# A change to a kernel

A Trainium2 kernel in raw Bass. Each change is traced through the code before it is run; then its result is given, and at the end why.

## The inputs

From the reference program:

~~~python
D_MODEL = 1024
BATCH = 1
SEQ = 512
DEPTH = 1
DEC_BATCH = 8
DEC_SEQ = 4
PAST_LEN = 4096
PAGE_SIZE = 128
MIX_WIDTH = D_MODEL
GROUP_W = MIX_WIDTH // 4
D_FF = 2816
NORM_EPS = 1e-6
A_CONV = 3
A_COLS = 3 * GROUP_W
B_CONV = 31
B_LN_EPS = 1e-5
B_COLS = 2 * GROUP_W
C_HEAD = 64
C_HEADS = GROUP_W // C_HEAD
C_DECAY_LORA = 32
C_A_LORA = 32
C_V_LORA = 16
C_G_LORA = 64
C_GN_EPS = 64e-5
C_COLS = 3 * GROUP_W + C_DECAY_LORA + C_A_LORA + C_G_LORA
POOL_WINDOWS = (2, 4, 8, 16)
POOL_GROUPS = len(POOL_WINDOWS)
POOL_GW = GROUP_W // POOL_GROUPS
POOL_BUF = max(POOL_WINDOWS) - 1
D_COLS = GROUP_W
IN_COLS = A_COLS + B_COLS + C_COLS + D_COLS
kernel_name = 'hymba_style_conv_rwkv7_pool_macaron_decoder_step'
~~~

The reference program's inputs, by name, type and shape:

~~~text
x_prompt: float32 [1, 512, 1024]
x_sample: float32 [8, 4, 1024]
state_conv_a: float32 [1, 8, 2, 256]
state_conv_b: float32 [1, 8, 30, 256]
state_shift_c: float32 [1, 8, 896]
state_wkv_c: float32 [1, 8, 4, 64, 64]
state_pool_d: float32 [1, 8, 15, 256]
ffn1_pre_g: float32 [1, 1024]
ffn1_post_g: float32 [1, 1024]
ffn1_w_gate: float32 [1, 1024, 2816]
ffn1_w_up: float32 [1, 1024, 2816]
ffn1_w_down: float32 [1, 2816, 1024]
mix_pre_g: float32 [1, 1024]
mix_post_g: float32 [1, 1024]
w_in: float32 [1, 1024, 2432]
w_out: float32 [1, 1024, 1024]
a_conv_w: float32 [1, 3, 256]
b_conv_w: float32 [1, 31, 256]
b_conv_b: float32 [1, 256]
b_ln_g: float32 [1, 256]
b_ln_b: float32 [1, 256]
c_mu: float32 [1, 896]
c_w0: float32 [1, 256]
c_w2: float32 [1, 32, 256]
c_a0: float32 [1, 256]
c_a2: float32 [1, 32, 256]
c_g2: float32 [1, 64, 256]
c_v0: float32 [0, 256]
c_v1: float32 [0, 256, 16]
c_v2: float32 [0, 16, 256]
c_k_k: float32 [1, 256]
c_k_a: float32 [1, 256]
c_r_k: float32 [1, 4, 64]
c_ln_g: float32 [1, 256]
c_ln_b: float32 [1, 256]
d_w: float32 [1, 4, 64, 64]
d_scale: float32 [1, 256]
ffn2_pre_g: float32 [1, 1024]
ffn2_post_g: float32 [1, 1024]
ffn2_w_gate: float32 [1, 1024, 2816]
ffn2_w_up: float32 [1, 1024, 2816]
ffn2_w_down: float32 [1, 2816, 1024]
~~~

## The kernel

This version passes the check below. Parts that the changes do not touch are left out, as marked.

~~~python
import numpy as np
from contextlib import ExitStack
import concourse.bass as bass
from concourse import mybir
F32 = mybir.dt.float32
F32R = mybir.dt.float32r
ALU = mybir.AluOpType
ACT = mybir.ActivationFunctionType
MUL, ADD, SUB = ALU.mult, ALU.add, ALU.subtract
P = 128
D = 1024
KD = D // P
# ... lines 13 to 21 left out
C = 64
# ... lines 23 to 41 left out
for _name, _k in (("ident", P), ("ones", P), ("hb", P), ("mask", C + P), ("lev", 6 * C), ("scan", N), ("cnt", 32),
# ... lines 43 to 53 left out
def constants():
    c = np.zeros((P, NCON), np.float32)
    s, t = np.arange(P)[:, None], np.arange(P)[None, :]
    c[:, CCOL["ident"]:][:, :P] = s == t
# ... lines 58 to 61 left out
    for n, b in enumerate(LEVELS):
        r, q = s % C, t[:, :C]
        near = (r // (2 * b) == q // (2 * b)) & (r // b != q // b)
        c[:, CCOL["lev"] + n * C:][:, :C] = near & (r < q if n == 0 else r > q) | (r == q)
# ... lines 66 to 81 left out
def program(nc, a, o):
    with ExitStack() as ctx:
        sems = {}
        def S(name):
            if name not in sems:
                sems[name] = ctx.enter_context(nc.semaphore(name))
            return sems[name]
# ... lines 89 to 155 left out
        nib = at("wkv", "nib", [2, 2, C])
# ... lines 157 to 161 left out
        tt_ = at("wkv", "tt", [2, 2, 2, C])
        tf = at("wkv", "tf", [2, 2, C])
        xx = at("wkv", "xx", [2, 2, C])
# ... lines 165 to 191 left out
        ps = ctx.enter_context(nc.psum_tensor("ps", [P, 8, 512], F32))
        def pair(n):
            return ps[:, 2 * n:2 * n + 2, 0:H]
        def C_(name, n=P, k=0, rows=P):
            return con[0:rows, CCOL[name] + k:CCOL[name] + k + n]
        def par_(name, k):
            return par[:, PCOL[name] + k:PCOL[name] + k + 1]
        ident, ones, hb = C_("ident"), C_("ones"), C_("hb")
# ... lines 200 to 211 left out
        def split_hi(act, u0, i, s, k, skip=0):
# ... lines 213 to 215 left out
            act.activation(wh[:, s % 4, 0:k, :], raw[:, s % RAW, 0:k, :], ACT.Copy
# ... lines 217 to 225 left out
        def product(pe, out, s, order, right_h, right_l, before=None, opens=True, closes=True, parts=(0, 1)):
# ... lines 227 to 245 left out
        def spread_root_pe(pe):
            pe.wait_ge(S("n_rec"), 1)
            for t in range(6):
                k, j = divmod(t, 3)
                wide = P if j < 2 else H - 2 * P
                last = pe.matmul(ps[:, 6 + k, P * j:P * j + wide], st[:, 2, t:t + 1].to_broadcast([P, P]),
                                 ident[:, P - wide:P], start=True, stop=True)
            last.then_inc(S("n_spread"), 1)
        def root_act(act):
            act.wait_ge(S("n_first"), 1)
            act.activation(st[:, 1, 0:6], st2[:, 0, 0:6], ACT.Sqrt, scale=1.0 / D, bias=C_("eps", 1)).then_inc(S("n_root"), 1)
        def rb_act(act):
            act.wait_ge(S("n_spread"), 1)
            act.activation(halves(rb[:]), pair(3), ACT.Copy).then_inc(S("n_rb"), 1)
# ... lines 260 to 278 left out
        def half_spread_pe(pe, n, h, second):
            pe.wait_ge(S("n_rec"), mark(n, h, second) + 1)
            src = st2[:, 3] if second else st[:, 2]
            for j in range(3):
                wide = P if j < 2 else H - 2 * P
                last = pe.matmul(ps[:, 4 + 2 * second + h, P * j:P * j + wide],
                                 src[:, 3 * h + j:3 * h + j + 1].to_broadcast([P, P]), ident[:, P - wide:P], start=True, stop=True)
            last.then_inc(S("n_spread"), 1)
        def half_root_act(act, n, h, second):
            if second:
                act.wait_ge(S("h_square"), 10 * (n // 2) + 5 * h + 5)
                act.activation(st2[:, 2, trio(h)], st2[:, 0, trio(h)], ACT.Sqrt, scale=1.0 / D, bias=C_("eps", 1)).then_inc(S("n_root"), 1)
            elif n == 3:
                act.wait_ge(S("n_sum"), mark(n, h) + 1)
                act.activation(st[:, 1, trio(h)], ps[:, h, 0:3], ACT.Sqrt, scale=1.0 / D, bias=C_("eps", 1)).then_inc(S("n_root"), 1)
# ... lines 294 to 296 left out
        def half_rb_act(act, n, h, second):
            act.wait_ge(S("n_spread"), mark(n, h, second) + 1)
            act.activation((rb if second else rbp)[:, part_of(h)], ps[:, 4 + 2 * second + h, 0:H], ACT.Copy,
# ... lines 300 to 385 left out
        def first_act(act):
            for k in range(KD):
                act.wait_ge(S(f"in_x{k}"), 16)
                act.activation(xh[:, k], x[:, k], ACT.Copy, scale=par_("g0", k)).then_inc(S("n_xh"), 1)
# ... lines 390 to 402 left out
        def high_act(act, n, h, k):
            c = part_of(h)
            act.wait_ge(S("h_x_new"), row(n, h, k) + 1 - KD)
            act.activation(xh[:, k, c], x[:, k, c], ACT.Copy, scale=par_(f"g{n + 1}", k)).then_inc(S("n_xh"), 1)
# ... lines 407 to 756 left out
        def steps(t, at_, pad):
            return t[..., at_:at_ + NB * (pad + NT)].rearrange("p (b c) -> p b c", c=pad + NT)[:, :, pad:]
        def comp(t):
            return t.rearrange("p (b c) -> p b c", c=NT)
        def pieces(dst, m, at_, pad):
            src = pair(in_pair(m))
            return ((dst[:, pad:pad + H], src[:, 0], rb[:, 0:H]), (dst[:, pad + H:pad + NP_], src[:, 1, 0:HP], rb[:, H:NP_]),
                    (steps(dst, at_, pad), comp(src[:, 1, HP:H]), comp(rb[:, NP_:N])))
# ... lines 765 to 806 left out
            z1 = zb[:, p, k:k + NP_]
            z2 = zb[:, p, 542:].rearrange("p (b c) -> p b c", c=34)[:, :, k:k + NT]
            y1, y2 = yb[:, p, 0:NP_], comp(yb[:, p, DT])
            if k == 0:
                eng.tensor_scalar(y1, z1, w, par_("bb", p), MUL, ADD)
                return eng.tensor_scalar(y2, z2, w, par_("bb", p), MUL, ADD)
            eng.scalar_tensor_tensor(y1, z1, w, y1, MUL, ADD)
            return eng.scalar_tensor_tensor(y2, z2, w, y2, MUL, ADD)
        def mixer_pool(pool):
            pool.wait_ge(S("in_sta"), 16)
            pool.wait_ge(S("n_rb"), 5)
            pool.wait_ge(S("h_x_new"), 2 * KD)
            z = lambda name, k, c: stap[:, SCOL[name]:SCOL[name] + 2 * NB * c].rearrange("p (i b c) -> p i b c", i=2, c=c)[:, k]
            pool.memset(pc[:, :, 0:1], 0.0)
            pool.tensor_copy(pc[:, :, 513:].rearrange("p i (b c) -> p i b c", c=5)[:, :, :, 0],
                             stap[:, 0:7 * NB].rearrange("p (i b) -> p i b", b=NB)).then_inc(S("pads"), 1)
            pool.memset(ub[:, :, 0:2], 0.0)
            pool.memset(zb[:, :, 0:30], 0.0)
            for i in range(2):
                pool.tensor_copy(ub[:, i, 514:].rearrange("p (b c) -> p b c", c=6)[:, :, 0:2], z("u", i, 2))
                last = pool.tensor_copy(zb[:, i, 542:].rearrange("p (b c) -> p b c", c=34)[:, :, 0:30], z("z", i, 30))
            last.then_inc(S("pads"), 1)
            in_out(pool, V1)
            s3 = so[:, 0:7 * (1 + NB)].rearrange("p (i c) -> p i c", i=7)
            pool.tensor_copy(s3[:, :, 0:1], pc[:, :, 512:513])
            pool.tensor_copy(s3[:, :, 1:], pc[:, :, 513:].rearrange("p i (b c) -> p i b c", c=5)[:, :, :, 4]).then_inc(S("so"), 1)
            pool.wait_ge(S("xm"), 7)
            pool.wait_ge(S("so"), 1)
            pool.memset(db[:, :, 0:15], 0.0)
            for i in range(2):
                last = pool.tensor_copy(db[:, i, 527:].rearrange("p (b c) -> p b c", c=19)[:, :, 0:15], z("d", i, 15))
            last.then_inc(S("pads"), 1)
            in_out(pool, DD1)
            pool.wait_ge(S("lora"), 6)
            pool.wait_ge(S("pads"), 3)
            pool.tensor_tensor(d1[:, :, 1:], db[:, :, 1:], db[:, :, :-1], ADD).then_inc(S("pool_d"), 1)
            pool.wait_ge(S("pool_d"), 1)
            pool.tensor_tensor(d2[:, :, 3:], d1[:, :, 3:], d1[:, :, 1:-2], ADD).then_inc(S("pool_d"), 1)
            pool.wait_ge(S("pool_d"), 2)
            pool.tensor_tensor(d1[:, 1, 7:], d2[:, 1, 7:], d2[:, 1, 3:-4], ADD).then_inc(S("pool_d"), 1)
            pool.wait_ge(S("pool_d"), 3)
            pool.tensor_tensor(d2[64:P, 1, 15:], d1[64:P, 1, 15:], d1[64:P, 1, 7:-8], ADD).then_inc(S("pool_d"), 1)
            do = Chain(pool, "pool_steps")
            pool.wait_ge(S("pool_d"), 4)
            pool.wait_ge(S("fac"), 2)
            pool.wait_ge(S("out_d"), OUT_D * 16)
            pool.wait_ge(S("out_a"), OUT_A * 16)
            in_out(pool, NIN - 1)
            do(pool.memset(sst[:], 0.0))
            pool.sem_inc(S("c_zero"), 1)
            for t in range(4):
                wkv_pool(pool, t, do)
        NSTAGE = 13
        HOPS = {0: "in0", 1: "u0", 2: "s0", 3: "in1", 4: "u1", 5: "s1", 6: "y"}
        BESIDE = {(0, 2): "q0", (0, 3): "q1", (0, 5): "q2", (0, 6): "q3", (0, 8): "q4", (0, 10): "q5", (0, 12): "q6",
                  (1, 1): "q7", (1, 3): "q8", (1, 5): "q9", (1, 7): "w2", (1, 9): "x0", (1, 11): "x1",
                  (2, 1): "w3", (2, 3): "y0", (2, 5): "y1", (2, 7): "y2", (2, 9): "y3",
                  (3, 11): "b_mean", (3, 12): "b_var"}
        RING = []
        for t in range(4):
            for s in range(NSTAGE):
                RING.append(("r", t, s))
                step = BESIDE.get((t, s), "none")
                if step[0] in "qx":
                    RING.append((step[0], int(step[1:])))
                if step in ("b_mean", "b_var"):
                    RING.append(("b", 0 if step == "b_mean" else 1))
        RING += [("spare",), ("b", 2)]
        def place(name):
            return RING.index(name)
        def bank(name, p):
            return ps[:, 2 * (place(name) % 2) + p]
        def left(pe, name, p):
            if name[0] == "r":
                pe.wait_ge(S(f"r{name[2]}"), 2 * name[1] + p + 1)
            elif name[0] == "q":
                pe.wait_ge(S(f"q{name[1]}"), p + 1)
            elif name[0] == "x":
                pe.wait_ge(S("q10"), name[1] + 1)
            else:
# ... lines 887 to 893 stand in the diff
        def freed_all(pe, k):
            for name in RING[-4:]:
                if place(name) % 2 == k and name[0] != "spare":
                    for p in range(2):
                        left(pe, name, p)
        def wait_job(eng, t, s, p):
            eng.wait_ge(S("job"), (t * NSTAGE + s) * 2 + p + 1)
        hp = [slice(0, 64), slice(64, P)]
        HC = "p (h c) -> p h c"
        def span(t, c):
            return slice(P * t + C * c, P * t + C * c + C)
        def keys(of, rows, p, t, c):
            return of[p][rows, 2 * P * t + P * c:2 * P * t + P * c + P]
        def rows(c):
            return hp[1 - c]
        def cols(c):
            return slice(C * (1 - c), C * (1 - c) + C)
        def wkv_pe(pe, t, s):
            tok_ = slice(P * t, P * t + P)
            def job(p):
                freed(pe, ("r", t, s), p)
                return bank(("r", t, s), p)
            for p in range(2):
                if s == 0:
                    b = job(p)
                    for c in range(2):
                        pe.transpose(b[:, P * c:P * c + P], keys(hk, slice(0, P), p, t, c), ident)
                    last = pe.transpose(b[:, 2 * P:3 * P], v[:, p, tok_], ident)
# ... lines 922 to 948 stand in the diff
                b = [job(h) for h in range(2)]
                for p in range(2):
                    for c in range(2):
                        at_ = (2 * p + 1 - c) * P
                        for h in range(2):
                            last = pe.matmul(b[h][:, at_:at_ + P].rearrange("p (a n) -> p a n", a=2), keys(sk, hp[h], p, t, c),
                                             ar[hp[h], p, :, span(t, c)], start=True, stop=True)
                last.then_inc(S("job"), 2)
            if s == 4:
                if t >= 2:
                    pe.wait_ge(S("c_u"), 2 * (t - 2) + 2)
                for p in range(2):
                    pe.wait_ge(S("ak"), 2 * t + 2)
                    pe.wait_ge(S("r0"), 2 * t + p + 1)
                    for h in range(2):
                        k = P * p + C * h
                        for c in range(2):
                            last = pe.matmul(ps[rows(c), 4 + t % 2, k:k + C], akb[hp[c], p, h], bv[hp[c], t % 2, p, 2, C * h:C * h + C],
                                             start=k == 0, stop=t == 0, skip_group_check=True)
                if t == 0:
                    last.then_inc(S("c_injob"), 1)
        def chain_pe(pe, t, hop):
            if hop == "none":
                return
            k = t % 2
            if hop in ("in0", "in1"):
                c = int(hop[2])
                ch = 2 * t + c
                if ch:
                    pe.wait_ge(S("c_s"), ch)
                    for p in range(2):
                        last = pe.matmul(ps[rows(c), 4 + k, P * p:P * p + P], ar[:, p, 0, span(t, c)], sst[:, (ch - 1) % 2, p],
                                         start=False, stop=True, skip_group_check=True)
                    last.then_inc(S("c_injob"), 1)
                    pe.wait_ge(S("dg"), 2 * t + c)
                    for p in range(2):
                        pe.matmul(ps[:, 6, P * p:P * p + P], dg[:, p, c], sst[:, (ch - 1) % 2, p], start=p == 0, stop=False,
                                  skip_group_check=True)
                if c == 1:
                    out_pe(pe, t, 0)
            elif hop in ("u0", "u1"):
                c = int(hop[1])
                pe.wait_ge(S("c_in"), 2 * t + c + 1)
                for p in range(2):
                    pe.wait_ge(S("r12"), 2 * t + p + 1)
                    for h in range(2):
                        q = P * p + C * h
                        last = pe.matmul(ps[rows(c), 4 + k, 256 + q:256 + q + C], tf[rows(c), p, h],
                                         rhs[rows(c), p, C * h:C * h + C], start=True, stop=True)
                last.then_inc(S("c_ujob"), 1)
            elif hop in ("s0", "s1"):
                c = int(hop[1])
                ch = 2 * t + c
                pe.wait_ge(S("uv"), t + 1)
                pe.wait_ge(S("c_u"), ch + 1)
                for p in range(2):
                    last = pe.matmul(ps[:, 6, P * p:P * p + P], bv[:, k, p, c], uv[:, k, p, c], start=ch == 0 and p == 0, stop=True,
                                     skip_group_check=True)
                last.then_inc(S("c_sjob"), 1)
            else:
                out_pe(pe, t, 1)
        def out_pe(pe, t, c):
            ch, k = 2 * t + c, t % 2
            if c == 0 and t:
                pe.wait_ge(S("y_out"), t)
            if c == 0:
                pe.wait_ge(S("r1"), 2 * t + 2)
            for p in range(2):
                own = slice(P * p + C * c, P * p + C * c + C)
                if ch:
                    pe.matmul(ps[:, 7, own], sst[:, (ch - 1) % 2, p], ar[:, p, 1, span(t, c)], start=p + c == 0, stop=False,
                              skip_group_check=True)
                for h in range(2):
                    last = pe.matmul(ps[hp[h], 7, own], uv[:, k, p, c, C * h:C * h + C], rbk[:, k, p, h, cols(c)],
                                     start=ch == 0 and p == 0, stop=True, skip_group_check=True)
            if c == 1:
                last.then_inc(S("c_yjob"), 1)
        def wkv_act(act, t, s):
            def done(p):
                wait_job(act, t, s, p)
                return bank(("r", t, s), p)
# ... lines 1030 to 1041 stand in the diff
            two = "p (a b) -> p a b"
            if hop in ("in0", "in1"):
                c = int(hop[2])
                act.wait_ge(S("c_injob"), 2 * t + c + 1)
                act.activation(rhs[rows(c)], ps[rows(c), 4 + k, 0:256].rearrange(two, a=2), ACT.Copy).then_inc(S("c_in"), 1)
            if hop in ("u0", "u1"):
                c = int(hop[1])
                act.wait_ge(S("c_ujob"), 2 * t + c + 1)
                act.activation(uv[rows(c), k, :, c], ps[rows(c), 4 + k, 256:512].rearrange(two, a=2), ACT.Copy).then_inc(S("c_u"), 1)
            if hop in ("s0", "s1"):
                ch = 2 * t + int(hop[1])
                act.wait_ge(S("c_sjob"), ch + 1)
                act.wait_ge(S("c_zero"), 1)
                for h in range(2):
                    dst = sst[hp[h], ch % 2, :, C * h:C * h + C] if ch < NC_ - 1 else sfin[hp[h]]
                    last = act.activation(dst, ps[hp[h], 6, 0:256].rearrange(two, a=2)[:, :, C * h:C * h + C], ACT.Copy)
                last.then_inc(S("c_s"), 1)
            if hop == "y":
                act.wait_ge(S("c_yjob"), t + 1)
                act.activation(yc[:, :, P * t:P * t + P], ps[:, 7, 0:256].rearrange(two, a=2), ACT.Copy).then_inc(S("y_out"), 1)
        def wkv_pool(pool, t, do):
            for s in range(NSTAGE):
                if s == 0:
                    pool.wait_ge(S("r0"), 2 * t + 2)
                    do(pool.tensor_copy(uv[0:64, t % 2, :, 0], bv[0:64, t % 2, :, 2]))
                    do(pool.tensor_copy(uv[64:P, t % 2, :, 1], bv[64:P, t % 2, :, 2]))
                    pool.sem_inc(S("uv"), 1)
                q_pool(pool, BESIDE.get((t, s), "none"), do)
            for c in range(2):
                if t or c:
                    if t:
                        pool.wait_ge(S("c_s"), 2 * t)
                    for p in range(2):
                        do(pool.tensor_scalar(dg[:, p, c], ident, pend[:, p, 2 * t + c:2 * t + c + 1], None, MUL))
                    pool.sem_inc(S("dg"), 1)
        def wkv_dve(dve, t, s, fill):
            def done(p):
                wait_job(dve, t, s, p)
                return bank(("r", t, s), p)
            if s == 1:
                quads = "p (i c w k) -> p i c w k"
                ick = "p i (c k) -> p i c k"
                def part(h):
                    return done(h).rearrange(quads, i=2, c=2, w=2)
                def own(c, kind):
                    two = ps[hp[c if kind == "b" else 1 - c], 2 * (place(("r", t, 1)) % 2):2 * (place(("r", t, 1)) % 2) + 2]
                    return two.rearrange("p h (i c w k) -> p h i c w k", i=2, c=2, w=2)[:, :, :, c, 0]
                hik = "p i h k -> p h i k"
                strict = C_("mask", C).unsqueeze(1).unsqueeze(1)
                upto = C_("mask", P, C).rearrange(HC, h=2).unsqueeze(1).to_broadcast([P, 2, 2, C])
                wait_job(dve, t, s, 1)
                for c in range(2):
                    dve.tensor_tensor(nib[hp[c]].rearrange(hik), own(c, "b"), strict[hp[c]].to_broadcast([64, 2, 2, C]), MUL).then_inc(S("near"), 1)
                four = "p i h k -> p (i h) k"
                dve.wait_ge(S("near"), 2 * t + 2)
                dve.tensor_tensor(nib[:].rearrange(four), nib[:].rearrange(four), C_("idc", C).unsqueeze(1).to_broadcast([P, 4, C]), ADD
                                  ).then_inc(S("unit"), 1)
                dve.wait_ge(S("unit"), t + 1)
                dve.tensor_tensor(tt_[:, :, 1], nib[:], C_("lev", C).unsqueeze(1).unsqueeze(1).to_broadcast([P, 2, 2, C]), MUL).then_inc(S("tt1"), 1)
                for c in range(2):
                    r = hp[1 - c]
                    dve.tensor_tensor(akb[r].rearrange(hik), own(c, "k"), strict[r].to_broadcast([64, 2, 2, C]), MUL).then_inc(S("ak"), 1)
                for h in range(2):
                    dve.tensor_tensor(rbk[:, t % 2, :, h].rearrange(ick, c=2), part(h)[:, :, :, 1], upto, MUL).then_inc(S("r1"), 1)
# ... lines 1106 to 1114 stand in the diff
        def wait_q(eng, s, p):
            eng.wait_ge(S("q_job"), 2 * s + p + 1)
        def sample(of, p, k):
            return of[p][:, 2 * NP_ + NS * k:2 * NP_ + NS * k + NS]
        def q_pe(pe, step):
            hp = [slice(0, 64), slice(64, P)]
            def job(s, p):
                freed(pe, ("q", s), p)
                return bank(("q", s), p)
            for p in range(2):
                if step == "q0":
                    b = job(0, p)
                    for k, src in enumerate((v[:, p, DT], sample(hk, p, 0))):
                        pe.transpose(b[0:NS, P * k:P * k + P], src, ident)
                    for k, src in enumerate((v[:, p, DT], sample(hk, p, 1))):
                        last = pe.matmul(b[NS:2 * NS, P * k:P * k + P], src, ident, start=True, stop=True)
                    last.then_inc(S("q_job"), 1)
                if step in ("q1", "q2"):
                    h = int(step[1]) - 1
                    b = job(1 + h, p)
                    for k in range(2):
                        last = pe.matmul(b[0:NS, 64 * k:64 * k + 64].rearrange("p (a b) -> p a b", a=2), sample(sk, p, k)[hp[h]],
                                         ar[hp[h], p, :, DT], start=True, stop=True)
                    last.then_inc(S("q_job"), 1)
                if step == "q3":
                    b = job(3, p)
                    pe.wait_ge(S("in_s0"), 16)
                    for h in range(2):
                        for n in range(NB):
                            own = slice(NP_ + NT * n, NP_ + NT * n + NT)
                            last = pe.matmul(b[hp[h], 0:2 * NS].rearrange("p (k t) -> p k t", k=2)[:, :, NT * n:NT * n + NT],
                                             s0t[hp[h], p, n], ar[hp[h], p, :, own], start=True, stop=True)
                    last.then_inc(S("q_job"), 1)
                if step == "q4":
                    b = job(4, p)
                    pe.wait_ge(S("q_lev"), p + 1)
                    for h in range(2):
                        last = pe.matmul(b[0:NS, NS * h:NS * h + NS], qnlv[0:NS, 0, p, h], ident[0:NS, 0:NS], start=True, stop=True)
                    last.then_inc(S("q_job"), 1)
                if step == "q5":
                    b = job(5, p)
                    pe.wait_ge(S("q4"), p + 1)
                    for h in range(2):
                        last = pe.matmul(b[0:NS, NS * h:NS * h + NS], qnlv[0:NS, 1, p, h], qtt[0:NS, p, 0, h], start=True, stop=True)
                    last.then_inc(S("q_job"), 1)
                if step == "q6":
                    b = job(6, p)
                    pe.wait_ge(S("q5"), p + 1)
                    for h in range(2):
                        last = pe.matmul(b[0:NS, NS * h:NS * h + NS], qxx[0:NS, p, h], qtt[0:NS, p, 1, h], start=True, stop=True)
                    last.then_inc(S("q_job"), 1)
                if step == "q7":
                    b = job(7, p)
                    pe.wait_ge(S("q3"), p + 1)
                    pe.wait_ge(S("q2"), p + 1)
                    pe.wait_ge(S("q0"), p + 1)
                    pe.matmul(b[0:NS, 0:P], qs0[:, p, 0], ident, start=True, stop=False)
                    for h in range(2):
                        last = pe.matmul(b[0:NS, C * h:C * h + C], qakr[0:NS, p, h, 0], qbkv[0:NS, p, 0, C * h:C * h + C],
                                         start=False, stop=h == 1)
                    last.then_inc(S("q_job"), 1)
                if step == "q8":
                    b = job(8, p)
                    pe.wait_ge(S("q7"), p + 1)
                    for h in range(2):
                        last = pe.matmul(b[0:NS, C * h:C * h + C], qtt[0:NS, p, 1, h], qrhs[0:NS, p, C * h:C * h + C],
                                         start=True, stop=True)
                    last.then_inc(S("q_job"), 1)
                if step == "q9":
                    b = job(9, p)
                    pe.wait_ge(S("q8"), p + 1)
                    for h in range(2):
                        out = b[hp[h], 0:NS]
                        pe.matmul(out, qtu[0:NS, p, C * h:C * h + C], qnrb[0:NS, p, h, 1], start=True, stop=False)
                        last = pe.matmul(out, qbkv[0:NS, p, 0, C * h:C * h + C], qakr[0:NS, p, h, 1], start=False, stop=True)
                    last.then_inc(S("q_job"), 1)
            if step[0] == "x":
                p = int(step[1])
                freed(pe, ("x", p), p)
                b = bank(("x", p), p)
                for h in range(2):
                    pe.wait_ge(S("ex"), 2 * p + h + 1)
                    last = pe.matmul(b[hp[h], 0:NB * C], qbkv[0:2 * NS, p, 1, C * h:C * h + C], ex[2 * p + h][0:2 * NS],
                                     start=True, stop=True)
                last.then_inc(S("q_job"), 1)
            if step == "b_mean":
# ... lines 1201 to 1205 left out
                for p in range(2):
                    for n in range(2):
                        last = pe.matmul(bank(("b", 0), n)[:, 0:H], ones, yb[:, p, n * H:n * H + H], start=p == 0, stop=p == 1)
                last.then_inc(S("b_mean"), 1)
            if step == "b_var":
# ... lines 1211 to 1213 left out
                for t in range(5):
                    for p in range(2):
                        last = pe.matmul(bank(("b", 1), 0)[:, t:t + 1], tmp2[:, p, tok(t)], ones[:, 0:1], start=p == 0, stop=p == 1)
                last.then_inc(S("b_sum"), 1)
            if step == "b_root":
# ... lines 1219 to 1221 left out
                for t in range(4):
                    pe.matmul(bank(("b", 2), 0)[:, tok(t)], st[:, 2, t:t + 1].to_broadcast([P, P]), ident, start=True, stop=True)
                pe.matmul(bank(("b", 2), 1)[:, 0:NS], st[:, 2, 4:5].to_broadcast([P, P]), ident[:, P - NS:P], start=True, stop=True
                          ).then_inc(S("b_spread"), 1)
        def q_act(act, step):
# ... lines 1227 to 1238 left out
            for p in range(2):
                if step == "q0":
                    wait_q(act, 0, p)
                    act.activation(qbkv[0:2 * NS, p], bank(("q", 0), p)[0:2 * NS, 0:2 * P].rearrange("p (k c) -> p k c", k=2), ACT.Copy
                                   ).then_inc(S("q0"), 1)
                if step == "q3":
                    wait_q(act, 3, p)
                    act.activation(qs0[:, p], bank(("q", 3), p)[:, 0:2 * NS].rearrange("p (k t) -> p k t", k=2), ACT.Copy).then_inc(S("q3"), 1)
                if step == "q5":
                    wait_q(act, 5, p)
                    act.activation(qxx[0:NS, p], bank(("q", 5), p)[0:NS, 0:2 * NS].rearrange(TWO, h=2), ACT.Copy).then_inc(S("q5"), 1)
                if step == "q7":
                    wait_q(act, 7, p)
                    act.activation(qrhs[0:NS, p], bank(("q", 7), p)[0:NS, 0:P], ACT.Copy).then_inc(S("q7"), 1)
                if step == "q8":
                    wait_q(act, 8, p)
                    act.activation(qtu[0:NS, p], bank(("q", 8), p)[0:NS, 0:P], ACT.Copy).then_inc(S("q8"), 1)
# ... lines 1256 to 1258 left out
            if step == "b_var":
                act.wait_ge(S("b_sum"), 1)
                act.activation(st[:, 1, 0:5], bank(("b", 1), 0)[:, 0:5], ACT.Sqrt, scale=1.0 / G, bias=C_("eps", 1, 1)).then_inc(S("b_dev"), 1)
        def spread_samples(pool, n, rows, src):
            sel = con[rows, CCOL["bsel"]:CCOL["bsel"] + 8].unsqueeze(2).to_broadcast([NS, NB, C])
            return pool.tensor_tensor(ex[n][rows].rearrange("p (b c) -> p b c", c=C), src.unsqueeze(1).to_broadcast([NS, NB, C]), sel, MUL)
# ... lines 1265 to 1276 left out
        def q_dve(dve, step):
# ... lines 1278 to 1281 left out
            for p in range(2):
                if step in ("q1", "q2"):
                    h = int(step[1]) - 1
                    wait_q(dve, 1 + h, p)
                    mask = C_("smask", 64, rows=NS).rearrange("p (k c) -> p k c", k=2)
                    for w in range(2):
                        last = dve.tensor_tensor(qnak[0:NS, p, h, w], bank(("q", 1 + h), p)[0:NS, 64 * w:64 * w + 64].rearrange(
                            "p (k c) -> p k c", k=2), mask, MUL)
                    last.then_inc(S(step), 1)
                if step == "q2":
                    dve.wait_ge(S("q2"), p + 1)
                    for k in range(2):
                        last = dve.tensor_tensor(qnlv[0:NS, k, p], qnrb[0:NS, p, :, 0],
                                                 C_("slev", NS, k * NS, NS).unsqueeze(1).to_broadcast([NS, 2, NS]), MUL)
                    last.then_inc(S("q_lev"), 1)
                if step == "q4":
                    wait_q(dve, 4, p)
                    idb = C_("ident", NS, rows=NS).unsqueeze(1).to_broadcast([NS, 2, NS])
                    dve.tensor_tensor(qtt[0:NS, p, 1], qnlv[0:NS, 0, p], idb, ADD)
                    dve.tensor_tensor(qtt[0:NS, p, 0], bank(("q", 4), p)[0:NS, 0:2 * NS].rearrange(TWO, h=2), idb, ADD).then_inc(S("q4"), 1)
                if step == "q6":
                    wait_q(dve, 6, p)
                    dve.wait_ge(S("q4"), p + 1)
                    dve.tensor_tensor(qtt[0:NS, p, 1], bank(("q", 6), p)[0:NS, 0:2 * NS].rearrange(TWO, h=2), qtt[0:NS, p, 1], ADD
                                      ).then_inc(S("q6"), 1)
                if step == "q9":
                    wait_q(dve, 9, p)
                    dve.wait_ge(S("q3"), p + 1)
                    dve.tensor_tensor(yc[:, p, DT], bank(("q", 9), p)[:, 0:NS], qs0[:, p, 1], ADD).then_inc(S("q9"), 1)
                if step == ("x0", "x1")[p]:
                    wait_q(dve, 10, p)
                    for n in range(NB):
                        last = dve.scalar_tensor_tensor(s0t[:, p, n], s0t[:, p, n], pend[:, p, NC_ + n:NC_ + n + 1],
                                                        bank(("x", p), p)[:, C * n:C * n + C], MUL, ADD)
                    last.then_inc(S("q10"), 1)
            if step == "b_root":
                dve.wait_ge(S("b_spread"), 1)
                for p in range(2):
                    g = par_("bg", p)
                    dve.scalar_tensor_tensor(yb[:, p, 0:NP_], bank(("b", 2), 0), g, yb[:, p, 0:NP_], MUL, MUL)
                    dve.scalar_tensor_tensor(yb[:, p, DT], bank(("b", 2), 1)[:, 0:NS], g, yb[:, p, DT], MUL, MUL).then_inc(S("b_norm"), 1)
# ... lines 1323 to 1331 left out
        def split_y_hi(act, n):
            act.activation(xh[:, Y_ORDER[n]], y32[Y_ORDER[n]], ACT.Copy).then_inc(S("y_hi"), 1)
# ... lines 1334 to 1440 left out
        def spread_pe(pe, big, small, p):
            for t in range(5):
                out, right = (ps[:, big, tok(t)], ident) if t < 4 else (ps[:, small, 0:NS], ident[:, P - NS:P])
                for h in range(2):
                    c = (p * 5 + t) * 2 + h
                    last = pe.matmul(out[C * h:C * h + C], st[:, 2, c:c + 1].to_broadcast([P, C]), right, start=True, stop=True)
            return last
        def mixer_act(act):
            for m in range(3, NIN + 2):
# ... lines 1450 to 1454 left out
                if m == 19:
                    for p in range(2):
                        act.wait_ge(S("d_map"), p + 1)
                        act.activation(halves(yd[:, p]), pair(2 + p), ACT.Copy, scale=par_("ds", p)).then_inc(S("d_out_y"), 1)
# ... lines 1459 to 1470 left out
                if m == 7:
                    for p in range(2):
                        act.wait_ge(S("lora"), 4 + p + 1)
                        act.activation(halves(gg[:, p]), pair(2 + p), ACT.Copy).then_inc(S("lora_out"), 1)
# ... lines 1475 to 1505 left out
            act.activation(st[:, 1, 0:20], ps[:, 4, 0:20], ACT.Sqrt, scale=1.0 / C, bias=C_("eps", 1, 2)).then_inc(S("c_root"), 1)
# ... lines 1507 to 1519 left out
        def mixer_dve(dve):
# ... lines 1521 to 1591 left out
            for m in range(2, NIN + 2):
# ... lines 1593 to 1627 left out
                if m == 7:
                    for p in range(2):
                        dve.wait_ge(S("lora_out"), p + 1)
                        do(dve.tensor_tensor_scan(ll[:, p], C_("scan", N), bt[:, p], 0.0, MUL, ADD))
                        dve.tensor_tensor(bt[:, p], ll[:, p], bt[:, p], SUB)
                        l1, l2 = ll[:, p, 0:NP_].rearrange("p (k c) -> p k c", c=C), comp(ll[:, p, DT])
                        dve.tensor_tensor(kh[:, p, 0:NP_].rearrange("p (k c) -> p k c", c=C),
                                          l1[:, :, C - 1:C].to_broadcast([P, NC_, C]), l1, SUB)
                        dve.tensor_tensor(comp(kh[:, p, DT]), l2[:, :, NT - 1:NT].to_broadcast([P, NB, NT]), l2, SUB
# ... lines 1637 to 1856 left out
~~~

## The check

Each version is built for the chip and then run in the instruction-level simulator with its race detector on. The run must end, and the outputs must be finite and agree with the reference within bounds. A version can fail by a data race, a semaphore race, a deadlock, NaN or inf, wrong values, a read of memory that it has not written, or a refusal by the build. The simulator fills memory that was never written with NaN and refuses most reads of bytes that still belong to an earlier tile.

## Change 1, to the kernel above

~~~diff
--- before.py
+++ after.py
@@ -887,7 +887,8 @@
                 pe.wait_ge(S(("b_cen", "b_dev", "b_norm")[name[1]]), (2, 1, 2)[name[1]])
         def freed(pe, name, p):
             n = place(name) - 2
-            while n >= 0 and (RING[n][0] == "spare" or RING[n][0] == "x" and RING[n][1] != p):
+            while n >= 0 and (RING[n][0] == "spare" or RING[n][0] == "x" and RING[n][1] != p
+                              or RING[n][0] == "r" and RING[n][2] >= 2 and p):
                 n -= 2
             if n >= 0:
                 left(pe, RING[n], p)
@@ -922,27 +923,32 @@
                 elif s == 1:
                     continue
                 elif s == 2:
-                    b = job(p)
-                    pe.wait_ge(S("tt1"), t + 1)
+                    if p == 0:
+                        b = job(0)
+                        pe.wait_ge(S("tt1"), t + 1)
                     for h in range(2):
                         for c in range(2):
-                            last = pe.matmul(b[hp[c], C * h:C * h + C], tt_[hp[c], p, 1, h], ident[hp[c], C * c:C * c + C],
+                            last = pe.matmul(b[hp[c], P * p + C * h:P * p + C * h + C], tt_[hp[c], p, 1, h], ident[hp[c], C * c:C * c + C],
                                              start=True, stop=True)
                 elif s % 2:
-                    pe.wait_ge(S(f"r{s - 1}"), 2 * t + p + 1)
-                    b = job(p)
+                    if p == 0:
+                        pe.wait_ge(S(f"r{s - 1}"), 2 * t + 2)
+                        b = job(0)
                     for h in range(2):
                         for c in range(2):
-                            last = pe.matmul(b[hp[c], C * h:C * h + C], nib[hp[c], p, h], tt_[hp[c], p, 0, h], start=True, stop=True)
+                            last = pe.matmul(b[hp[c], P * p + C * h:P * p + C * h + C], nib[hp[c], p, h], tt_[hp[c], p, 0, h],
+                                             start=True, stop=True)
                 else:
-                    pe.wait_ge(S(f"r{s - 1}"), 2 * t + p + 1)
-                    b = job(p)
+                    if p == 0:
+                        pe.wait_ge(S(f"r{s - 1}"), 2 * t + 2)
+                        b = job(0)
                     for h in range(2):
+                        at_ = 2 * P * p + C * h
                         if s < 12:
                             for c in range(2):
-                                pe.matmul(b[hp[c], C * h:C * h + C], tt_[hp[c], p, 1, h], xx[hp[c], p, h], start=True, stop=True)
+                                pe.matmul(b[hp[c], at_:at_ + C], tt_[hp[c], p, 1, h], xx[hp[c], p, h], start=True, stop=True)
                         for c in range(2):
-                            last = pe.matmul(b[hp[c], P + C * h:P + C * h + C], xx[hp[c], p, h], tt_[hp[c], p, 1, h],
+                            last = pe.matmul(b[hp[c], P + at_:P + at_ + C], xx[hp[c], p, h], tt_[hp[c], p, 1, h],
                                              start=True, stop=True)
                 last.then_inc(S("job"), 1)
             if s == 1:
@@ -1030,12 +1036,17 @@
             for p in range(2):
                 if s == 0:
                     act.activation(bv[:, t % 2, p].rearrange("p a b -> p (a b)"), done(p)[:, 0:3 * P], ACT.Copy).then_inc(S("r0"), 1)
-                if s == 2:
-                    act.activation(tt_[:, p, 0], done(p)[:, 0:P].rearrange(HC, h=2), ACT.Copy).then_inc(S("r2"), 1)
-                if s in (4, 6, 8, 10):
-                    act.activation(tt_[:, p].rearrange("p k h c -> p (k h c)"), done(p)[:, 0:2 * P], ACT.Copy).then_inc(S(f"r{s}"), 1)
-                if s == 12:
-                    act.activation(tf[:, p], done(p)[:, P:2 * P].rearrange(HC, h=2), ACT.Copy).then_inc(S("r12"), 1)
+            if s >= 2 and s % 2 == 0:
+                wait_job(act, t, s, 1)
+                both = bank(("r", t, s), 0)
+            if s == 2:
+                act.activation(tt_[:, :, 0].rearrange("p i h c -> p i (h c)"), both[:, 0:2 * P].rearrange("p (i n) -> p i n", i=2), ACT.Copy
+                               ).then_inc(S("r2"), 2)
+            if s in (4, 6, 8, 10):
+                act.activation(tt_[:].rearrange("p i k h c -> p (i k h c)"), both, ACT.Copy).then_inc(S(f"r{s}"), 2)
+            if s == 12:
+                act.activation(tf[:].rearrange("p i h c -> p i (h c)"), both.rearrange("p (i k n) -> p i k n", i=2, k=2)[:, :, 1], ACT.Copy
+                               ).then_inc(S("r12"), 2)
         yc = ar[:, :, 0, :]
         def chain_act(act, t, hop):
             k = t % 2
@@ -1106,9 +1117,9 @@
                 fill(2 if t else 3)
             elif s % 2:
                 l = s // 2
-                for p in range(2):
-                    dve.tensor_tensor(xx[:, p], done(p)[:, 0:P].rearrange(HC, h=2),
-                                      C_("lev", C, l * C).unsqueeze(1).to_broadcast([P, 2, C]), MUL).then_inc(S(f"r{s}"), 1)
+                wait_job(dve, t, s, 1)
+                dve.tensor_tensor(xx[:].rearrange("p i h c -> p (i h) c"), bank(("r", t, s), 0)[:, 0:2 * P].rearrange("p (a c) -> p a c", a=4),
+                                  C_("lev", C, l * C).unsqueeze(1).to_broadcast([P, 4, C]), MUL).then_inc(S(f"r{s}"), 2)
                 fill(2 if t else 3)
         DT = slice(NP_, N)
         TWO = "p (h c) -> p h c"
~~~

### Trace

1. The diff, in order.
 - `freed`: for p=1 the backward walk also skips ring entries `("r", t, s>=2)`.
 - `wkv_pe` s=2: both p write bank 0 of the pair, at columns `P*p + C*h`. `job(0)` and the `tt1` wait occur once.
 - `wkv_pe` odd s>=3: same columns, one wait `r{s-1} >= 2t+2`.
 - `wkv_pe` even s>=4: columns `2P*p + C*h`, and `P +` that.
 - `wkv_act`: one merged copy per even stage into `tt_` or `tf`, each with `then_inc(..., 2)`.
 - `wkv_dve`: one merged `xx` multiply per odd stage, inc 2.

2. Ring places. t=0 gives r0..r2 = 0,1,2, q0=3, r3=4, q1=5, r4=6, r5=7, q2=8, r6=9, q3=10, r7=11, r8=12, q4=13, r9=14, r10=15, q5=16, r11=17, r12=18, q6=19. t=1 starts at r0=20, r1=21, q7=22, r2=23, r3=24, q8=25, r4=26, r5=27, q9=28, r6=29, r7=30, r8=31, r9=32, x0=33, r10=34, r11=35, x1=36, r12=37. t=2 fills 38..50. t=3 has r0=51 through r11=62, b0=63, r12=64, b1=65, spare=66, b2=67.

3. Does the new skip lose a real occupant of a p=1 bank? Stages s=0 and s=1 still use both banks and are not skipped.
 - q0 (3), p=1: n=1, waits `r1 >= 2`.
 - q2 (8), p=1: 6, 4, 2 skipped, n=0, waits `r0 >= 2`.
 - r(1,0) at 20, p=1: 18 skipped, q5 at 16, waits `q5 >= 2`. r(1,1) at 21: q6, `q6 >= 2`.
 - x1 at 36: 34, 32, 30 skipped, q9, `q9 >= 2`.
 - r(2,0) at 38: x1 has index 1 equal to p, so `q10 >= 2`.
 - r(2,1) at 39: 37, 35, x0 at 33, 31, 29, 27 skipped, q8 at 25, `q8 >= 2`.
 - r(3,0) at 51: down to 39, `r1 >= 6`. r(3,1) at 52: down to 38, `r0 >= 6`.
 - If b0 at 63 asks for p=1, the walk ends at 51, `r0 >= 8`.
 Each stop is the last job that really wrote the bank, and no walk falls below 0 except the first two places, as before.

4. For p=0, `left` waits `r{s} >= 2t+1`. The merged reader moves the semaphore from 2t to 2t+2 when it has read all of bank 0, so the lower threshold cannot pass after half of the read. Example: r4 at place 6 waits `r3 >= 1`, met only by the single DVE multiply. No partial release exists.

5. Can a reader start while TensorE still writes p=1 into the shared bank? `wait_job(act, t, s, 1)` demands `(13t+s)*2+2`. For t=0, s=4 that is 10, which the second `last.then_inc(S("job"), 1)` reaches: s=0 gives 2, s=1 adds 2, s=2 and s=3 add 2 each, s=4 adds 2. The DVE wait for s=3 is 8. The Trainium skill's PSUM page says two engines on one bank and quadrant collide; here the two streams are separated by that wait and by `freed` afterwards.

6. Do the repeated `start=True` matmuls in one bank damage p=0's results? That skill page says `first_mm` clears bits over the bank's written quadrants and leaves data. Every one of these groups is a single matmul with `start=True, stop=True`, so nothing later accumulates onto cleared bits. Inputs on `hp[0]` write partitions 0..63 and inputs on `hp[1]` write 64..127, so the two row tiles write different quadrants.

7. Columns at even stages 4..10. p=1, h=1: `at_ = 256+64 = 320`, first product 320..383, second 448..511, inside 512. p=0 covers 0..127 and 128..255. All 512 columns are written on both halves before ACT copies `both`. `tt_` is `[2,2,2,C]`, flattened p*256 + k*128 + h*64, which equals the bank layout: k=0 holds `tt_.xx`, k=1 the other product, as the removed copy had it.

8. Stage 2: columns `128p + 64h`; source `(i n)` with n=128 goes to `tt_[:, :, 0]` merged to `(h c)`. Strides 64 and 1 merge. Stage 12: only `P + at_` is written, and the copy takes k=1 of `(i k n)`, columns 128..255 and 384..511. No unwritten or stale column is read. Shapes are [P,2,128] on both sides.

9. Odd stages: DVE reads columns 0..255 as a=4 blocks of 64, order (p,h), against `xx` as `(i h) c` and the mask broadcast to [P,4,C]. PE wrote `P*p + C*h`, all four blocks. One PSUM input, fp32 SBUF output: legal for VectorE. The ACT operands are fp32 reads of one bank, also legal.

10. Is an SBUF write-after-read opened? ACT at s=4 now overwrites both p of `tt_` at once, after job 10, which follows all PE reads of stages 3 and 4; matmuls complete in program order by the skill's tensor page. DVE overwrites `xx` at s=5 only after job 12, behind the s=4 reads. `tf` at s=12 waits for PE's second stage job, later than the `u0`/`u1` reads placed earlier in the queue; the wait is stronger than the former per-p one. PE at s=6 reads `tt_[..,1]` after s=5 waited `r4 >= 2t+2`, and `xx` after `r5 >= 2t+2`.

11. Could the joined waits close a cycle? PE s=3 needs `r2 = 2t+2`, needing both s=2 jobs, which need `tt1` and `freed`. PE s=4 needs `r3`, from one DVE multiply needing both s=3 jobs. Every dependency goes to an earlier stage. The chain waits `r12 >= 2t+p+1` are satisfied by the single +2. Totals per t remain 2, so t=3 ends at 8.

12. Tail: `freed_all` looks at `("r",3,12)`, waiting `r12 >= 7` and `>= 8`. The real last user of its pair's second bank is r(3,1). The lines calling `freed_all` and those before the b jobs are left out; the printed functions still give safe thresholds.

13. Names: `b` is set at p=0 and kept for p=1 in the same function. `done` still serves s=0. `tt_[:]`, `xx[:]` and `tf[:]` use the form already applied to `nib[:]`.

14. Weighing: the riskiest new access is a reuse of a p=1 bank after many skipped entries, as for r(2,1), closed by `left` at q8; next is the 512-column ACT read, closed by `wait_job(act, t, s, 1)`. No fault was found, so the forecast is that the version ends with correct values.

Verdict before the run: it passes the check (chance of passing: 92 in 100).

### Result

The version passed the check. It also gave the right result on a Trainium2 chip.

## Why change 1 passed

A near version failed with a data race:

~~~text
PsumBankConflict: PSUM bank conflict (core 0): PE WRITE(ps) and the earlier DVE READ(ps) both use PSUM bank 3, partitions 0-31, and nothing orders them: the earlier instruction is DVE instruction #575 and engine PE is only synchronized with DVE instructions through #574.
Prior Instruction I-9320 : DVE TensorTensor wait:S[job]>=30 out=[dt.float32@rbk_79_set+640:[[1024, 128], [256, 2], [1, 128]]] in=[dt.float32@ps_set+1600:[[4096, 128], [128, 4], [1, 64]], dt.float32@con_set+448:[[1741, 128], [0, 2], [1, 128]]] op=AluOpType.mult  update:S[r1]++1
[cut]
~~~

From that version to this one:

~~~diff
--- before.py
+++ after.py
@@ -888,5 +888,6 @@
         def freed(pe, name, p):
             n = place(name) - 2
-            while n >= 0 and (RING[n][0] == "spare" or RING[n][0] == "x" and RING[n][1] != p):
+            while n >= 0 and (RING[n][0] == "spare" or RING[n][0] == "x" and RING[n][1] != p
+                              or RING[n][0] == "r" and RING[n][2] >= 2 and p):
                 n -= 2
             if n >= 0:
~~~

The weak place is the idle second bank. From stage 2 on, a ring stage fills only `bank(name, 0)`, yet the next p=1 user looks back for a bank-freeing job. q8 sits at ring place 25, banks 2 and 3. Two places back is r(1,2), which no longer touches bank 3. The last real occupant there is r(1,1), place 21, read by DVE for `rbk`.

The added condition `RING[n][0] == "r" and RING[n][2] >= 2 and p` skips place 23. `left` then waits `r1 >= 2*1+1+1 = 4`, after both `rbk` reads.

Without it, q8 with p=1 waits `r2 >= 4`, signalled by ACT. That chain reaches DVE only through `tt1`, issued before the `rbk` reads, and through stage 2's `job(0)`, which waits `r1 >= 3`. This matches the message: DVE #575 reads after `job >= 30`, which is (13+1)*2+2 for t=1, s=1, and PE is synchronized only through #574. The writer is likely q8: bank 3, and `b[0:NS]` fits partitions 0-31. The message does not name it.

The deciding rule, that two engines on one bank and quadrant need an order, comes from the message and from the Trainium skill's PSUM page.

The trace in hindsight. The forecast was right. Step 3 decided it: its walks recount correctly, and so do the ring places in step 2 and the job values 8, 10 and 12 in steps 5 and 10. The gap is in coverage: step 3 never walks q8 at place 25, the likely site of the near failure, and step 14 picks r(2,1) instead, although the general claim in step 3 does cover q8. Step 10 on `tf` and step 12 on `freed_all` rest on call sites that are left out; for the tail, `r12 >= 8` follows the DVE work through `r11`. The clean run settles these order doubts for the checker, and the chip run gave right values.

To carry over. When merged jobs leave one bank of a rotating pair unused, walk every later user of that bank back to its last real reader, and check that the semaphore waited on is signalled after that reader, not by another engine's newer job that does not follow it.
